# A change to a kernel

A Trainium2 kernel in Tile for eight cores. Each change is traced through the code before it is run; then its result is given, and at the end why.

## The inputs

From the reference program:

~~~python
D_MODEL = 1024
BATCH = 1
SEQ = 512
DEPTH = 2
CTX_LEN = 256
GRID_W = 64
POOL_WIDTH = D_MODEL // 4
POOL_WINDOWS = (2, 4, 8, 16)
POOL_GROUP = POOL_WIDTH // len(POOL_WINDOWS)
SGU_WIDTH = D_MODEL // 4
SGU_HEADS = 4
SGU_HEAD_DIM = SGU_WIDTH // SGU_HEADS
SGU_CHUNK = 128
ATTN_WIDTH = D_MODEL - POOL_WIDTH - SGU_WIDTH
HEAD_DIM = 64
N_HEADS = ATTN_WIDTH // HEAD_DIM
N_KV_HEADS = 2
KV_GROUP = N_HEADS // N_KV_HEADS
KV_WIDTH = N_KV_HEADS * HEAD_DIM
Q_BLOCK = 128
ROPE_THETA = 10000.0
ROPE_AXIS_FREQS = HEAD_DIM // 4
MIX_WIDTH = POOL_WIDTH + SGU_WIDTH + ATTN_WIDTH
OFF_POOL = 0
OFF_U = OFF_POOL + POOL_WIDTH
OFF_V = OFF_U + SGU_WIDTH
OFF_Q = OFF_V + SGU_WIDTH
OFF_K = OFF_Q + ATTN_WIDTH
OFF_VAL = OFF_K + KV_WIDTH
IN_WIDTH = OFF_VAL + KV_WIDTH
N_EXPERTS = 16
EXPERT_FF = D_MODEL
EC_CAPACITY_FACTOR = 2
DN_ALPHA = (2 * DEPTH) ** 0.25
DN_BETA = (8 * DEPTH) ** -0.25
LN_EPS = 1e-6
kernel_name = "hybrid_pool_sgu_gqa_ec_moe_deepnorm"
~~~

The reference program's inputs, by name, type and shape, before any split over the cores:

~~~text
x: bfloat16 [1, 512, 1024]
c: bfloat16 [1, 1024]
ctx: bfloat16 [1, 256, 1024]
c_ctx: bfloat16 [1024]
w_mod: bfloat16 [2, 1024, 6144]
b_mod: bfloat16 [2, 6144]
w_in: bfloat16 [2, 1024, 1536]
pool_w: bfloat16 [2, 4, 64, 64]
pool_scale: bfloat16 [2, 256]
sgu_g: bfloat16 [2, 4, 64]
sgu_w: bfloat16 [2, 4, 128, 128]
sgu_b: bfloat16 [2, 4, 128]
q_g: bfloat16 [2, 64]
k_g: bfloat16 [2, 64]
w_out: bfloat16 [2, 1024, 1024]
ln1_g: bfloat16 [2, 1024]
ln1_b: bfloat16 [2, 1024]
w_router: bfloat16 [2, 1024, 16]
w1: bfloat16 [2, 16, 1024, 1024]
w3: bfloat16 [2, 16, 1024, 1024]
w2: bfloat16 [2, 16, 1024, 1024]
ln2_g: bfloat16 [2, 1024]
ln2_b: bfloat16 [2, 1024]
~~~

## The kernel

This version passes the check below. Parts that the changes do not touch are left out, as marked.

~~~python
import numpy as np
import ml_dtypes
import concourse.bass as bass
import concourse.tile as tile
from concourse import mybir
F32, BF, I32 = mybir.dt.float32, mybir.dt.bfloat16, mybir.dt.int32
ACTF, ALU = mybir.ActivationFunctionType, mybir.AluOpType
AX = mybir.AxisListType
G8 = [list(range(8))]
ALPHA = 4.0 ** 0.25
EPS = 1e-6
ALL = ("core_a", "core_b", "hbm")
def input_shard_spec():
    return {
        "x": (None, ALL, None),
        "ctx": (None, ALL, None),
        "w1": (None, ALL, None, None),
        "w3": (None, ALL, None, None),
        "w2": (None, ALL, None, None),
    }
NB = 1024 + 256 + 96 + 768
def _per_core_consts():
# ... lines 23 to 26 left out
    for c in range(8):
        for nm, L, n, off, ni in (("x", 512, 64, 0, 4), ("c", 256, 32, 1024, 2)):
            b = np.zeros((128, ni, 4, n), np.float32)
            for i in range(ni):
# ... lines 31 to 37 left out
            out[c, :, off:off + ni * 4 * n] = b.reshape(128, -1)
# ... lines 39 to 42 left out
        for i in range(6):
            for j in range(128):
                R, p = j // 16, j % 16
                if i < 4 and R // 2 == c // 2:
                    out[c, (R % 2) * 64 + i * 16 + p, 1376 + i * 128 + j] = 1
                if i >= 4 and R // 4 == c // 4:
                    out[c, (R % 4) * 32 + (i - 4) * 16 + p, 1376 + i * 128 + j] = 1
# ... lines 50 to 68 left out
def kernel(tc, ins, outs):
    nc = tc.nc
    V, S, P, T = nc.vector, nc.scalar, nc.gpsimd, nc.tensor
    pc_np, rope_np = _per_core_consts()
    cb_np, cf_np = _shared_consts()
    pc_d = nc.inline_tensor(pc_np, name="pc_consts")
# ... lines 75 to 82 left out
    pid = nc.partition_id()
    from contextlib import ExitStack
    es = ExitStack()
    with es:
        cp = es.enter_context(tc.sbuf_pool(name="cp", bufs=1))
        ew = es.enter_context(tc.sbuf_pool(name="ew", bufs=6))
        wk = es.enter_context(tc.sbuf_pool(name="wk", bufs=1))
        w2p = es.enter_context(tc.sbuf_pool(name="w2p", bufs=2))
        pb = es.enter_context(tc.psum_pool(name="pb", bufs=2))
        psm = es.enter_context(tc.psum_pool(name="psm", bufs=2))
        ptp = es.enter_context(tc.psum_pool(name="ptp", bufs=2))
        def big():
            return pb.tile([128, 1024], F32, name="big")
        def sm():
            return psm.tile([128, 512], F32, name="sm")
        def tpt():
            return ptp.tile([128, 1024], BF, name="tpt")
        def gather(dst, src, pat, kind="repeat"):
            with tc.collective(replica_groups=G8, shared_outs=[dst], sems=1) as cc:
                (recv,) = cc.sems
                inc = cc.remote_dma_broadcast_einops(dst, src, remote_sem=recv, sizes=({"p": 16} if "(i p)" in pat or "(S p)" in pat or "(R p)" in pat else None), **{kind: pat})
                return cc.wait_inc(recv, inc, acquire=[dst])
        es.enter_context(tc.manual_schedule())
        DEP = mybir.DependencyInfo(mybir.DependencyClass.Sync, mybir.DependencyReason.DATA)
        def ld(out, in_, after=None, **kw):
            d = nc.sync.dma_start(out=out, in_=in_, **kw)
            if after is not None:
                tc.add_manual_dep(d.ins, after.ins.name, DEP, reason="keeps the exchange window free of weight loads")
            return d
# ... lines 112 to 114 left out
        def load_wma(l, after=None):
            src = ins["w_mod"][l, :, bass.ds(pid * 256, 256)].rearrange("(p k) n -> p k n", p=128)
            for h in range(2):
                ld(wm[l][:, 4 * h:4 * h + 4, 0:256], src[:, 4 * h:4 * h + 4, :], after)
        def load_wmb(l, after=None):
            src = ins["w_mod"][l, :, bass.ds(pid * 512 + 2048, 512)].rearrange("(p k) n -> p k n", p=128)
            for h in range(2):
                ld(wm[l][:, 4 * h:4 * h + 4, 256:768], src[:, 4 * h:4 * h + 4, :], after)
        def load_win(l, hb, after=None, hs=range(4)):
            src = ins["w_in"][l].rearrange("(k p) n -> p k n", p=128)
# ... lines 125 to 127 left out
            for h in hs:
                ld(t[:, 2 * h:2 * h + 2, :], src[:, 2 * h:2 * h + 2, hb * 768:(hb + 1) * 768], after)
        def load_wout(l, after=None, parts=(0, 1)):
            if l not in wout:
                wout[l] = ew.tile([128, 8, 1024], BF, name="wout", tag="ew")
            t = wout[l]
            w = ins["w_out"][l]
            for h in range(2):
                if 0 in parts:
                    ld(t[:, 2 * h:2 * h + 2, :], w[h * 256:h * 256 + 256, :].rearrange("(k p) n -> p k n", p=128), after)
            for h in range(2):
                if 1 in parts:
                    ld(t[h * 64:h * 64 + 64, 4:8, :], w[512 + h * 256:768 + h * 256, :].rearrange("(k p) n -> p k n", p=64), after)
        def load_e(l, e, nm, after=None, hs=range(4)):
            if (l, e, nm) not in EW:
                EW[l, e, nm] = ew.tile([128, 8, 1024], BF, name=f"{nm}_{l}_{e}", tag="ew")
            t = EW[l, e, nm]
            src = ins[nm][l, e].rearrange("(k p) n -> p k n", p=128)
            for h in hs:
                ld(t[:, 2 * h:2 * h + 2, :], src[:, 2 * h:2 * h + 2, :], after)
# ... lines 148 to 153 left out
        xin = wk.tile([96, 1024], BF, name="xin", tag="t2k", bufs=2)
        condr = cp.tile([128, 2, 8], BF, name="condr")
        nc.scalar.dma_start(out=condr[:, 0, :], in_=ins["c"][0, :].rearrange("(p k) -> p k", p=128))
        nc.scalar.dma_start(out=condr[:, 1, :], in_=ins["c_ctx"][:].rearrange("(p k) -> p k", p=128))
        ld(xin[0:64, :], ins["x"][0])
        ld(xin[64:96, :], ins["ctx"][0])
# ... lines 160 to 162 left out
        def load_brow(l):
            browt[l] = cp.tile([1, 768], BF, name="brow")
            ld(browt[l][:, 0:256], ins["b_mod"][l:l + 1, bass.ds(pid * 256, 256)])
            ld(browt[l][:, 256:768], ins["b_mod"][l:l + 1, bass.ds(pid * 512 + 2048, 512)])
# ... lines 167 to 171 left out
        nc.gpsimd.dma_start(out=gqk[:, :, 0, :], in_=ins["q_g"][:, :].unsqueeze(0).to_broadcast([96, 2, 64]))
        nc.gpsimd.dma_start(out=gqk[:, :, 1, :], in_=ins["k_g"][:, :].unsqueeze(0).to_broadcast([96, 2, 64]))
        rope = cp.tile([96, 128], F32, name="rope")
        nc.gpsimd.dma_start(out=rope[:], in_=rope_d[bass.ds(pid, 1), :, :].rearrange("o p n -> (o p) n"))
        ownb = cp.tile([96, 1], I32, name="ownb")
        nc.gpsimd.dma_start(out=ownb[:], in_=own_d[bass.ds(pid, 1), :, :].rearrange("o p n -> (o p) n"))
        cf = cp.tile([128, 193], F32, name="cf")
        ident, sel = cb[:, 0:128], cb[:, 128:704].rearrange("p (i m) -> p i m", i=6)
        identf, iota, slot = cf[:, 0:128], cf[:, 128:192], cf[:, 192:193]
        pc = cp.tile([128, NB], BF, name="pc")
        bandx = pc[:, 0:1024].rearrange("p (i g m) -> p i g m", i=4, g=4)
        bandc = pc[:, 1024:1280].rearrange("p (i g m) -> p i g m", i=2, g=4)
        Esel = pc[:, 1280:1376]
        perm = pc[:, 1376:2144].rearrange("p (i j) -> p i j", i=6)
        sgt = cp.tile([96, 2, 256], BF, name="sgt")
        swt = cp.tile([128, 2, 4, 128], BF, name="swt")
        sbt = cp.tile([128, 2, 4], BF, name="sbt")
# ... lines 189 to 203 stand in the diff
            ld(cf[:], cf_d[:, :], a)
        lnp = {}
        def load_ln(l, nms, after=None):
            for nm in nms:
                lnp[l, nm] = wk.tile([96, 1024], BF, name="t" + nm, tag="ln" + nm[-1])
                ld(lnp[l, nm][:], ins[nm][l:l + 1, :].to_broadcast([96, 1024]), after)
        S.preload_act_table_set("natural_log_exp_and_others")
        def warm(n):
            ps = ptp.tile([128, 512], F32, name="warm", tag="tpt")
            for _ in range(n):
                T.matmul(ps[:], onesb[:, 0:128], onesb[:, 0:512], start=True, stop=True)
        warm(10)
        sc1_ = cp.tile([128, 2, 8], F32, name="scond_e")
        V.tensor_scalar(sc1_[:], condr[:], -80.0, None, ALU.max)
        S.activation(sc1_[:], sc1_[:], ACTF.Exp, scale=-1.0)
# ... lines 219 to 223 left out
        V.tensor_copy(scr[:, :, 0:64], scond[:, :, 0:1].to_broadcast([128, 8, 64]))
        V.tensor_copy(scr[:, :, 64:96], scond[:, :, 1:2].to_broadcast([128, 8, 32]))
        mall, mrow, half = {}, {}, {}
        def mod_cols(l):
            ps = big()
            for k in range(8):
                for j in range(2):
                    T.matmul(ps[:, 2 * j:2 * j + 2], wm[l][:, k, j * 128:(j + 1) * 128], scond[:, k, :], start=(k == 0 and j == 0), stop=False)
            for j in range(2):
                T.matmul(ps[:, 2 * j:2 * j + 2], browt[l][0:1, j * 128:(j + 1) * 128], onesb[0:1, 0:2], start=False, stop=(j == 1))
            mine = cp.tile([128, 4], F32, name=f"mmine{l}")
            half["mm", l] = V.tensor_copy(mine[:], ps[:, 0:4])
            ev = cp.tile([128, 8, 4], F32, name=f"mall{l}")
            mall[l] = ev
# ... lines 238 to 248 stand in the diff
        def mod_gather(l):
            t = wk.tile([96, 8, 512], BF, name="modt")
            half["modt", l] = gather(t[:], mrow[l][:], "R p f -> S p R f")
            f = t[:].rearrange("p r n -> p (r n)")
            modt[l] = {nm: f[:, j * 1024:(j + 1) * 1024] for nm, j in (("g1", 0), ("sh2", 1), ("sc2", 2), ("g2", 3))}
        def mod_prep1(l):
            m = mall[l][:].rearrange("p r (j c) -> p (r j) c", c=2)
            SC = wk.tile([128, 8, 96], BF, name="SC")
            SH = wk.tile([128, 8, 96], BF, name="SH")
            for c, lo, n in ((0, 0, 64), (1, 64, 32)):
                V.tensor_scalar(SC[:, :, lo:lo + n], m[:, 8:16, c:c + 1].to_broadcast([128, 8, n]), 1.0, None, ALU.add)
                V.tensor_copy(SH[:, :, lo:lo + n], m[:, 0:8, c:c + 1].to_broadcast([128, 8, n]))
            return SC, SH
        sp = {}
        def prep_rope(l):
            d = sp.setdefault(l, {})
            for nm, g, sc in (("k", 1, 1.0), ("q", 0, 0.125)):
# ... lines 266 to 269 left out
                half["rope", l] = V.scalar_tensor_tensor(B[:, 32:64], rope[:, 96:128], sc, gqk[:, l, g, 0:32], ALU.mult, ALU.mult)
                d["A" + nm], d["B" + nm] = A, B
        def prep_sgu(l):
            d = sp.setdefault(l, {})
            wx = wk.tile([128, 4, 4, 64], BF, name="wx")
            d["wx"] = wx
            pq = sm()
            for h in range(4):
                T.matmul(pq[:, h * 96:(h + 1) * 96], swt[:, l, h, :], Esel, start=True, stop=True)
            wq = wk.tile([128, 4, 96], BF, name="wq")
            S.copy(wq[:].rearrange("p h m -> p (h m)"), pq[:, 0:384])
            yield
            for i0 in range(0, 4, 2):
                px = sm()
                for i in range(2):
                    T.matmul(px[:, i * 256:(i + 1) * 256], perm[:, i0 + i, :], wq[:, :, 0:64], start=True, stop=True)
                S.copy(wx[:, i0:i0 + 2].rearrange("p i h m -> p (i h m)"), px[:])
                yield
            if l == 0:
                wc = wk.tile([128, 2, 4, 32], BF, name="wc")
                pcx = sm()
                for i in range(2):
                    T.matmul(pcx[:, i * 128:(i + 1) * 128], perm[:, 4 + i, :], wq[:, :, 64:96], start=True, stop=True)
                S.copy(wc[:].rearrange("p i h m -> p (i h m)"), pcx[:, 0:256])
                d["wc"] = wc
                yield
# ... lines 296 to 302 left out
        def stats_end(n):
# ... lines 304 to 310 left out
            S.activation(rs[0:n, 0:1], mv[0:n, 2:3], ACTF.Ln, bias=epst[0:n], scale=-1.0)
            S.activation(rs[0:n, 1:2], rs[0:n, 0:1], ACTF.Exp, scale=-0.5)
# ... lines 313 to 319 left out
        HS = (slice(0, 512), slice(512, 1024))
        cur = wk.tile([96, 1024], F32, name="cur")
        def nb_T(mv, rs):
            nb = wk.tile([96, 1024], BF, name="nb", tag="t2k", bufs=2)
# ... lines 324 to 326 left out
            V.tensor_scalar(nb[:, HS[0]], cur[:, HS[0]], mv[:, 0:1], rs, ALU.subtract, ALU.mult)
            S.activation(nb[:, HS[1]], cur[:, HS[1]], ACTF.Identity, bias=nmr[:], scale=rs)
            for k in range(8):
                T.transpose(tp[:, k * 96:(k + 1) * 96], nb[:, k * 128:(k + 1) * 128], ident[0:96, 0:96])
            return tp
        sum_tile()
        for h in range(2):
            V.tensor_scalar(cur[:, HS[h]], xin[:, HS[h]], 1.0, None, ALU.mult, ALU.add, accum_out=sA[0][:, h:h + 1])
            square_half(xin[:, HS[h]], 96, h)
        nxt = stats_end(96)
        mod_cols(0)
# ... lines 338 to 344 stand in the diff
            ni = nt // 16
            d = sp.setdefault(l, {})
            SC, SH = sc_sh
            tp = tp0 if l == 0 else nb_T(*nxt)
            if l == 1:
                warm(5)
            hT = wk.tile([128, 8, 96], BF, name="hT", tag="hT")
            for h in range(2):
                ks = slice(4 * h, 4 * h + 4)
                V.tensor_tensor(hT[:, ks], tp[:, h * 384:(h + 1) * 384].rearrange("p (k t) -> p k t", k=4), SC[:, ks], ALU.mult)
                V.tensor_tensor(hT[:, ks], hT[:, ks], SH[:, ks], ALU.add)
            def zproj(c0, n, nt, pool=sm):
                ps = pool()
                for k in range(8):
                    T.matmul(ps[0:nt, 0:n], hT[:, k, 0:nt], win[l, c0 // 768][:, k, c0 % 768:c0 % 768 + n], start=(k == 0), stop=(k == 7))
                return ps
            def rope_rms(zz, nh, n, nm, outs_):
                sq = wk.tile([96, 8, 64], F32, name="ropesq", tag="u2k", bufs=4)
                S.activation(sq[0:n, 0:nh], zz, ACTF.Square)
                A, B = d["A" + nm], d["B" + nm]
                t1 = wk.tile([96, 8, 64], F32, name="ropet1", tag="u2k", bufs=4)
                t2 = wk.tile([96, 8, 64], F32, name="ropet2", tag="u2k", bufs=4)
                V.tensor_tensor(t1[0:n, 0:nh], zz, A[0:n].unsqueeze(1).to_broadcast([n, nh, 64]), ALU.mult)
                ms = wk.tile([96, 8], F32, name="ropems")
                V.tensor_reduce(ms[0:n, 0:nh], sq[0:n, 0:nh], AX.X, ALU.add)
                S.activation(ms[0:n, 0:nh], ms[0:n, 0:nh], ACTF.Ln, bias=epst[0:n], scale=1.0 / 64)
                S.activation(ms[0:n, 0:nh], ms[0:n, 0:nh], ACTF.Exp, scale=-0.5)
                V.tensor_tensor(t2[0:n, 0:nh, 0:32], zz[:, :, 32:64], B[0:n, 0:32].unsqueeze(1).to_broadcast([n, nh, 32]), ALU.mult)
                V.tensor_tensor(t2[0:n, 0:nh, 32:64], zz[:, :, 0:32], B[0:n, 32:64].unsqueeze(1).to_broadcast([n, nh, 32]), ALU.mult)
                V.tensor_tensor(t1[0:n, 0:nh], t1[0:n, 0:nh], t2[0:n, 0:nh], ALU.add)
                for o, lo, m in outs_:
                    half["rope_out", l] = V.tensor_tensor(o, t1[0:n, lo:lo + m], ms[0:n, lo:lo + m].unsqueeze(2).to_broadcast([n, m, 64]), ALU.mult)
# ... lines 377 to 387 left out
            KT = wk.tile([128, 8, 96], BF, name="KT", tag="KT")
            gather(KT[:], ktm[:], "R p f -> S p R f")
            pps = zproj(0, 256, 96)
            uvps = zproj(256, 512, 96, big)
            gv = wk.tile([96, 4, 64], F32, name="gv", tag="xg")
            gvf = gv[:].rearrange("p a b -> p (a b)")
            qr = wk.tile([96, 4, 2, 64], BF, name="qr")
            rope_rms(qps[0:nt, 0:512].rearrange("p (h d) -> p h d", h=8), 8, nt, "q",
                     [(qr[0:nt, :, g, :], 4 * g, 4) for g in range(2)])
            S.copy(payA[:, 128:384], pps[0:96, 0:256])
# ... lines 398 to 404 stand in the diff
            S.copy(usb[:], uvps[0:96, 0:512])
            gel = wk.tile([96, 512], F32, name="gel", tag="u2k", bufs=4)
            S.activation(gel[:], usb[:], ACTF.Square)
            tqv = tq[:, 0:384].rearrange("p (j t) -> p j t", j=4)
            for g in range(2):
                gs = slice(g * 64, g * 64 + 64)
                V.tensor_copy(qzx[gs, g], tqv[gs, :, 0:64])
            if l == 0:
                for g in range(2):
                    gs = slice(g * 64, g * 64 + 64)
# ... lines 415 to 418 left out
            GV = wk.tile([128, 6, 256], BF, name="GV")
            def vnorm_a():
# ... lines 421 to 425 left out
                S.activation(vrs[:], vmv[:, :, 1], ACTF.Ln, bias=epst[0:96], scale=1.0)
                S.activation(vrs[:], vrs[:], ACTF.Exp, scale=-0.5)
                V.tensor_tensor(gv[:], gv[:], vmv[:, :, 0:1].to_broadcast([96, 4, 64]), ALU.subtract)
            def vnorm_b():
                V.tensor_tensor(gv[:], gv[:], vrs[:].unsqueeze(2).to_broadcast([96, 4, 64]), ALU.mult)
                V.tensor_tensor(payV[:].rearrange("p (a b) -> p a b", a=4), gv[:], sgt[:, l, :].rearrange("p (a b) -> p a b", a=4), ALU.mult)
                half["GV", l] = gather(GV[:], payV[:], "R (i p) f -> S (R p) i f")
# ... lines 433 to 452 left out
            def exp_stage(jb):
# ... lines 454 to 457 left out
                S.activation(pr[:, 0:w], sps[:, 0:w], ACTF.Exp, bias=nm[:], scale=1.0, accum_out=ssum[:, 0:1])
# ... lines 459 to 479 left out
            def pv_stage(jb):
# ... lines 481 to 483 left out
                if g == 0:
                    ops[kind, a] = sm()
                o = ops[kind, a]
                for n, i in enumerate(idx):
                    T.matmul(o[gs, 0:128], GA[:, i, gs], pT[:, n * 128:(n + 1) * 128], start=(n == 0), stop=(n == len(idx) - 1))
# ... lines 489 to 497 left out
            def pool1():
                dps = sm()
                for g in range(4):
                    gl, gh = g % 2, g // 2
                    for i0, n_i, lo, n in segs:
                        band = bandx if i0 == 0 else bandc
                        for i in range(n_i):
                            T.matmul(dps[gl * 64:gl * 64 + 64, gh * 96 + lo:gh * 96 + lo + n],
                                          GA[:, i0 + i, 128 + g * 64:192 + g * 64], band[:, i, g, :], start=(i == 0), stop=(i == n_i - 1))
                V.tensor_copy(dT[:, :, 0:nt], dps[:, 0:192].rearrange("p (a t) -> p a t", a=2)[:, :, 0:nt])
            def pool2():
                pps2 = sm()
                for g in range(4):
                    gl, gh = g % 2, g // 2
                    gs = slice(gl * 64, gl * 64 + 64)
                    T.matmul(pps2[gs, gh * 96:gh * 96 + nt], poolwt[gs, l, gh, :], dT[gs, gh, 0:nt], start=True, stop=True)
                for gh in range(2):
                    S.activation(poolT[:, gh, 0:nt], pps2[:, gh * 96:gh * 96 + nt], ACTF.Copy, scale=d["psf"][:, gh:gh + 1])
            def sgu():
                mps = sm()
                for h in range(4):
                    hl, hh = h % 2, h // 2
                    gs = slice(hl * 64, hl * 64 + 64)
                    for i0, n_i, lo, n in segs:
                        wt = d["wx"] if i0 == 0 else d["wc"]
                        for i in range(n_i):
                            T.matmul(mps[gs, hh * 96 + lo:hh * 96 + lo + n], GV[:, i0 + i, h * 64:h * 64 + 64], wt[:, i, h, :],
                                          start=(i == 0), stop=False)
                        T.matmul(mps[gs, hh * 96 + lo:hh * 96 + lo + n], sbt[:, l, h:h + 1].to_broadcast([128, 64]), Esel[:, lo:lo + n], start=False, stop=True)
                V.tensor_tensor(sguT[:, :, 0:nt], mps[:, 0:192].rearrange("p (a t) -> p a t", a=2)[:, :, 0:nt], uT[:, :, 0:nt], ALU.mult)
            yst = {}
            def proj(kks, hs=(0, 1)):
                if "y" not in yst:
                    yst["y"] = [big(), big()]
                lts = [poolT[:, 0, 0:nt], poolT[:, 1, 0:nt], sguT[:, 0, 0:nt], sguT[:, 1, 0:nt]] + [attnT[:, j, 0:nt] for j in range(4)]
                for h in hs:
                    for kk in kks:
# ... lines 535 to 554 stand in the diff
                tu = tpt()
                for j in range(2):
                    T.transpose(tu[:, j * 96:j * 96 + nt], gu[0:nt, j * 128:(j + 1) * 128], ident[0:nt, 0:nt])
                S.copy(uT[:, :, 0:nt], tu[:, 0:192].rearrange("p (j t) -> p j t", j=2)[:, :, 0:nt])
            J = len(jobs)
            for n, jb in enumerate(jobs):
                if n + 2 < J:
                    s_stage(jobs[n + 2])
# ... lines 563 to 568 stand in the diff
                if n + 2 < J:
                    exp_stage(jobs[n + 2])
# ... lines 571 to 612 stand in the diff
                    proj(range(0, 6))
                    pv_stage(jb)
            for h in range(2):
                proj(range(6, 8), (h,))
            r = wk.tile([96, 1024], F32, name="r")
            def norm_out(lg, lb, outs_, stats=True, HS=HS):
                mv, rs = stats_end(nt)
                if stats:
                    sum_tile()
                for h in range(2):
                    V.scalar_tensor_tensor(r[0:nt, HS[h]], r[0:nt, HS[h]], mv[0:nt, 0:1], lnp[l, lg][0:nt, HS[h]], ALU.subtract, ALU.mult)
                for h in range(2):
                    V.scalar_tensor_tensor(outs_[h], r[0:nt, HS[h]], rs[0:nt], lnp[l, lb][0:nt, HS[h]], ALU.mult, ALU.add,
# ... lines 626 to 631 left out
            for h in range(2):
                V.tensor_tensor(r[0:nt, HS[h]], yps[h][0:nt, 0:512], modt[l]["g1"][0:nt, HS[h]], ALU.mult)
            for h in range(2):
                V.scalar_tensor_tensor(r[0:nt, HS[h]], cur[0:nt, HS[h]], ALPHA, r[0:nt, HS[h]], ALU.mult, ALU.add, accum_out=sA[0][0:nt, h:h + 1])
                square_half(r[0:nt, HS[h]], nt, h)
            V.tensor_scalar(modt[l]["sc2"], modt[l]["sc2"], 1.0, None, ALU.add)
            for h in norm_out("ln1_g", "ln1_b", [cur[0:nt, HS[h]] for h in range(2)]):
                pass
            mv, rs = stats_end(nt)
            h2 = wk.tile([96, 1024], BF, name="h2", tag="t2k", bufs=2)
            tmp = r
            tp = tpt()
            h2T = wk.tile([128, 8, 96], BF, name="h2T", tag="hT")
            for h in range(2):
                V.scalar_tensor_tensor(tmp[0:nt, HS[h]], cur[0:nt, HS[h]], mv[0:nt, 0:1], modt[l]["sc2"][0:nt, HS[h]], ALU.subtract, ALU.mult)
            for h in range(2):
                V.scalar_tensor_tensor(h2[0:nt, HS[h]], tmp[0:nt, HS[h]], rs[0:nt], modt[l]["sh2"][0:nt, HS[h]], ALU.mult, ALU.add)
# ... lines 649 to 654 stand in the diff
            lm = wk.tile([96, 1], F32, name="lm")
            V.tensor_reduce(lm[0:nt], lps[0:nt, 0:16], AX.X, ALU.max, negate=True)
            aff = wk.tile([96, 16], F32, name="aff")
            ls = wk.tile([96, 2], F32, name="ls")
            S.activation(aff[0:nt], lps[0:nt, 0:16], ACTF.Exp, bias=lm[0:nt], scale=1.0, accum_out=ls[0:nt, 0:1])
            V.reciprocal(ls[0:nt, 1:2], ls[0:nt, 0:1])
            V.tensor_scalar(aff[0:nt], aff[0:nt], ls[0:nt, 1:2], 1e-30, ALU.mult, ALU.max)
            affi = aff[:].bitcast(I32)
# ... lines 663 to 671 stand in the diff
            for e in range(2):
                for i in range(4):
                    T.transpose(rowx[e][:, i * 128:(i + 1) * 128], key[:, i, e:e + 1].to_broadcast([128, 128]), identf)
            if l == 0:
                rowc = [big(), big()]
                for e in range(2):
                    for i in range(2):
                        T.transpose(rowc[e][:, i * 128:(i + 1) * 128], key[:, 4 + i, e:e + 1].to_broadcast([128, 128]), identf)
            rank = [wk.tile([128, 6], F32, name=f"rank{e}") for e in range(2)]
            jk = w2p.tile([128, 768], BF, name="jk", tag="prob")
            jk2 = w2p.tile([128, 768], BF, name="jk2", tag="pn")
            for i in range(ni):
                row = rowx if i < 4 else rowc
                w = 512 if i < 4 else 256
                V.tensor_scalar(jk[:, 0:w], row[0][:, 0:w], key[:, i, 0:1], None, ALU.is_gt, ALU.add, accum_out=rank[0][:, i:i + 1])
                S.activation(jk2[:, 0:w], row[1][:, 0:w], ACTF.Sign, bias=nkey[:, i, 1:2], scale=1.0, accum_out=rank[1][:, i:i + 1])
# ... lines 688 to 692 left out
            for e in range(2):
                V.tensor_tensor(Sx[:, :, e, :], iota.unsqueeze(1).to_broadcast([128, 4, 64]), rank[e][:, 0:4].unsqueeze(2).to_broadcast([128, 4, 64]), ALU.is_equal)
                if l == 0:
                    V.tensor_tensor(Sc[:, :, e, :], iota[:, 0:32].unsqueeze(1).to_broadcast([128, 2, 32]), rank[e][:, 4:6].unsqueeze(2).to_broadcast([128, 2, 32]), ALU.is_equal)
            warm(10)
            xg = wk.tile([128, 8, 2, 96], BF, name="xg", tag="xg")
            if l == 0:
                cps = big()
                for k in range(8):
                    for i in range(2):
                        T.matmul(cps[:, k * 64:(k + 1) * 64], nall[:, 4 + i, k * 128:(k + 1) * 128], Sc[:, i].rearrange("p e r -> p (e r)"),
                                 start=(i == 0), stop=(i == 1))
                V.tensor_copy(xg[:, :, :, 64:96], cps[:, 0:512].rearrange("p (k e r) -> p k e r", k=8, e=2))
            for kh in range(2):
                xps = sm()
                for k in range(4):
                    for i in range(4):
                        T.matmul(xps[:, k * 128:(k + 1) * 128], nall[:, i, (4 * kh + k) * 128:(4 * kh + k + 1) * 128], Sx[:, i].rearrange("p e r -> p (e r)"),
                                 start=(i == 0), stop=(i == 3))
# ... lines 712 to 727 stand in the diff
                    V.tensor_copy(rkb[:, 0:ni, e], rank[e][:, 0:ni])
                ts_ = tpt()
                T.transpose(ts_[0:2 * ni, 0:128], rkb[:, 0:ni].rearrange("p i e -> p (i e)"), ident)
                rkT = wk.tile([12, 128], BF, name="rkT")
                S.copy(rkT[0:2 * ni], ts_[0:2 * ni, 0:128])
                ownr = wk.tile([12, 8, 16], BF, name="ownr")
                gather(ownr[0:2 * ni], rkT[0:2 * ni], "R q (S p) -> S q R p", "rearrange")
                keyb = wk.tile([128, 6, 2], BF, name="keyb")
                V.tensor_copy(keyb[:, 0:ni], key[:, 0:ni])
                gps = sm()
# ... lines 738 to 747 left out
            for e in range(2):
                for hb in range(2):
                    hp = big()
                    for o, nm in ((0, "w1"), (512, "w3")):
# ... lines 752 to 761 left out
                    S.activation(sl[:, :, 0:nt], sl[:, :, 0:nt], ACTF.Exp, scale=-1.0)
                    S.activation(sl[:, :, 0:nt], sl[:, :, 0:nt], ACTF.Ln, bias=onef[:], scale=1.0)
                    S.activation(sl[:, :, 0:nt], sl[:, :, 0:nt], ACTF.Exp, scale=-1.0)
                    V.tensor_tensor(sl[:, :, 0:nt], v1, sl[:, :, 0:nt], ALU.mult)
                    V.tensor_tensor(hid[e][:, hb * 4:hb * 4 + 4, 0:nt], sl[:, :, 0:nt], v3, ALU.mult)
                    if l == 0 and (e, hb) == (0, 0):
                        prep_rope(1)
            g2 = modt[l]["g2"]
            yp = {}
            pat = dict(repeat="R p f -> S p R f")
            if l == 0:
                load_win(1, 1, a)
                Y = [wk.tile([96, 1024], BF, name=f"Y{e}", tag="u2k", bufs=4) for e in range(2)]
# ... lines 775 to 788 stand in the diff
                for e in range(2):
                    for i in range(ni):
                        q = 2 * i + e
                        if l == 0:
                            ps_, o = (slice(0, 64), e * 512 + i * 128) if i < 4 else (slice(64, 96), e * 512 + i * 128 - 512)
                        else:
                            ps_, o = slice(e * 64, e * 64 + 64), i * 128
                        T.matmul(rb[ps_, o:o + 128], ident[0:2 * ni, q:q + 1].to_broadcast([2 * ni, ps_.stop - ps_.start]),
                                 ownr[0:2 * ni].rearrange("q r p -> q (r p)"), start=True, stop=True)
                blocks = [(slice(0, 64), e, 4, 0) for e in range(2)] + [(slice(64, 96), e, 2, 64) for e in range(2)] if l == 0 else [(slice(0, 128), 0, 4, 0)]
# ... lines 799 to 801 left out
            def combine(h, e, Yt, **se):
                for R in range(8):
                    T.matmul(mps2[h][0:nt, 0:512], own1h[:, e, R, 0:nt] if l else own1h[0:96, e, R, :], Yt(R),
                             start=(R == 0 and se["start"]), stop=(R == 7 and se["stop"]))
            def residual(h):
                V.scalar_tensor_tensor(r[0:nt, HS[h]], cur[0:nt, HS[h]], ALPHA, mps2[h][0:nt, 0:512], ALU.mult, ALU.add, accum_out=sA[0][0:nt, h:h + 1])
                square_half(r[0:nt, HS[h]], nt, h)
            sum_tile()
            down(0, 0)
            if l == 0:
                down(1, 0)
                scale(0, 0)
                scale(1, 0)
                own_slots()
                down(0, 1)
                scale(0, 1)
                ev1 = mod_cols(1)
                down(1, 1)
                scale(1, 1)
                outs_y = [Yg0[:], Yg1[:, 0], Yg1[:, 1], ev1[0][:]]
                srcs = [Y[0][:], Y[1][:, HS[0]], Y[1][:, HS[1]], ev1[1][:]]
                with tc.collective(replica_groups=G8, shared_outs=outs_y, sems=4) as cc:
                    inc = [0] * 4
                    def send(n):
                        inc[n] = cc.remote_dma_broadcast_einops(outs_y[n], srcs[n], remote_sem=cc.sems[n], **pat)
                    def arrive(n):
                        return cc.wait_inc(cc.sems[n], inc[n], acquire=[outs_y[n]])
# ... lines 829 to 835 left out
                    half["rec", l] = arrive(2)
                for _ in prep_sgu(1):
                    pass
                sc_sh = mod_prep1(1)
                mps2 = [big(), big()]
                for h in range(2):
                    combine(h, 0, lambda R: Yg0[:, R, HS[h]], start=True, stop=False)
                for h in range(2):
                    combine(h, 1, lambda R: Yg1[:, h, R, :], start=False, stop=True)
                    residual(h)
            else:
# ... lines 847 to 861 stand in the diff
                    residual(h)
            if l == 0:
                a = half["rec", 0]
                load_wmb(1, a)
                wout[1] = ew.tile([128, 8, 1024], BF, name="wout", tag="ew")
                load_win(1, 0, a)
                mr = mod_rows(1)
                load_wout(1, a)
                load_ln(1, ("ln1_g", "ln1_b"), a)
                for h in norm_out("ln2_g", "ln2_b", [cur[0:nt, HS[h]] for h in range(2)]):
                    pass
                nxt = stats_end(96)
                mr()
                mod_gather(1)
                warm(14)
            else:
                fin = wk.tile([64, 1024], BF, name="fin", tag="t2k", bufs=2)
# ... lines 879 to 882 left out
                for h in norm_out("ln2_g", "ln2_b", [fin[0:nt, c] for c in CUT], stats=False, HS=CUT):
                    gather(oa[h], fin[:, CUT[h]], "R (p i) f -> S (R p) i f")
                for h in range(2):
                    nc.sync.dma_start(out=ov[:, :, CUT[h]], in_=oa[h])
~~~

## The check

Each version is built for the chip and then run in the instruction-level simulator with its race detector on. The run must end, and the outputs must be finite and agree with the reference within bounds. A version can fail by a data race, a semaphore race, a deadlock, NaN or inf, wrong values, a read of memory that it has not written, or a refusal by the build. The simulator fills memory that was never written with NaN and refuses most reads of bytes that still belong to an earlier tile. Tile gives a tile its slot at its first write; tiles of one tag take their slots in the order in which the code first writes them, while other ready work may be reordered; a deadlock over slots is found when the kernel is built. The race detector takes semaphore waits and drains, with what follows from them, as order. Queue order serves between TensorE's matmuls and transposes, except in the row-tile case below; on another engine it does not order a compute instruction's write after an earlier compute instruction's read, whatever the distance. It also counts as data races, when nothing orders them, two engines on one PSUM bank and 32-partition quadrant, reads included; two matmuls from different row tiles of one tiling mode into one bank and quadrant; and two Pool instructions in which different Q7 cores both read or both write the same 16 partitions, the cores being counted from each operand's start partition. A wait on an engine's compute instruction covers its earlier compute instructions. Most reads of SBUF or PSUM bytes last written under another tensor's name are refused, padding included.

## Change 1, to the kernel above

~~~diff
--- before.py
+++ after.py
@@ -189,15 +189,15 @@
         poolwt = cp.tile([128, 2, 2, 64], BF, name="poolwt")
         pst = cp.tile([128, 2, 2], BF, name="pst")
         wrt = cp.tile([128, 2, 8, 16], BF, name="wrt")
-        def load_params():
-            ld(pc[:], pc_d[bass.ds(pid, 1), :, :].rearrange("o p n -> (o p) n"))
-            ld(sgt[:], ins["sgu_g"][:, :, :].rearrange("l h d -> l (h d)").unsqueeze(0).to_broadcast([96, 2, 256]))
-            ld(swt[:], ins["sgu_w"][:, :, :, :].rearrange("l h p q -> p l h q"))
-            ld(sbt[:], ins["sgu_b"][:, :, :].rearrange("l h p -> p l h"), allow_slow_non_contiguous=True)
+        def load_params(a):
+            ld(pc[:], pc_d[bass.ds(pid, 1), :, :].rearrange("o p n -> (o p) n"), a)
+            ld(sgt[:], ins["sgu_g"][:, :, :].rearrange("l h d -> l (h d)").unsqueeze(0).to_broadcast([96, 2, 256]), a)
+            ld(swt[:], ins["sgu_w"][:, :, :, :].rearrange("l h p q -> p l h q"), a)
+            ld(sbt[:], ins["sgu_b"][:, :, :].rearrange("l h p -> p l h"), a, allow_slow_non_contiguous=True)
             for gl in range(2):
                 for l in range(2):
-                    ld(poolwt[gl * 64:gl * 64 + 64, l, :, :], ins["pool_w"][l].rearrange("(gh gl) c o -> gl c gh o", gl=2)[gl])
-            ld(pst[:], ins["pool_scale"][:, :].rearrange("l (k p) -> p l k", p=128), allow_slow_non_contiguous=True)
+                    ld(poolwt[gl * 64:gl * 64 + 64, l, :, :], ins["pool_w"][l].rearrange("(gh gl) c o -> gl c gh o", gl=2)[gl], a)
+            ld(pst[:], ins["pool_scale"][:, :].rearrange("l (k p) -> p l k", p=128), a, allow_slow_non_contiguous=True)
         def load_params2(a):
             for l in range(2):
                 ld(wrt[:, l], ins["w_router"][l].rearrange("(k p) e -> p k e", p=128), a)
@@ -238,11 +238,14 @@
             if l == 0:
                 gather(ev[:], mine[:], "R p f -> S p R f")
             return ev, mine
-        def mod_rows(l):
-            mrow[l] = wk.tile([96, 512], BF, name="mrow")
-            ps = sm()
-            for k in range(8):
+        def mod_rows(l, part=None, ps=None):
+            if part in (None, 0):
+                mrow[l] = wk.tile([96, 512], BF, name="mrow")
+                ps = sm()
+            for k in {None: range(8), 0: range(4), 1: range(4, 8)}[part]:
                 T.matmul(ps[0:96, 0:512], scr[:, k, :], wm[l][:, k, 256:768], start=(k == 0), stop=False)
+            if part == 0:
+                return ps
             T.matmul(ps[0:96, 0:512], onesb[0:1, 0:96], browt[l][0:1, 256:768], start=False, stop=True)
             return lambda: S.copy(mrow[l][:], ps[0:96, 0:512])
         modt = {}
@@ -338,7 +341,7 @@
         tp0 = nb_T(*nxt)
         prep_rope(0)
         load_win(0, 0, half["rope", 0])
-        load_params()
+        load_wmb(0)
         sc_sh = mod_prep1(0)
         for l in range(2):
             nt = 96 if l == 0 else 64
@@ -398,7 +401,10 @@
             usb = wk.tile([96, 512], F32, name="usb", tag="u2k", bufs=4)
             GA = wk.tile([128, 6, 384], BF, name="GA", tag="b12")
             half["GA", l] = gather(GA[:], payA[:], "R (i p) f -> S (R p) i f")
-            warm(3)
+            if l == 0:
+                mps0 = mod_rows(0, 0)
+            else:
+                warm(3)
             tq = tpt()
             for j in range(4):
                 T.transpose(tq[:, j * 96:j * 96 + nt], qr[0:nt, j].rearrange("p g d -> p (g d)"), ident[0:nt, 0:nt])
@@ -535,20 +541,23 @@
                         T.matmul(yst["y"][h][0:nt, 0:512], lts[kk], wout[l][:, kk, HS[h]], start=(kk == 0), stop=(kk == 7))
             s_stage(jobs[0])
             s_stage(jobs[1])
-            warm(4)
+            if l == 0:
+                mr0 = mod_rows(0, 1, mps0)
+            else:
+                warm(4)
             red_stage(jobs[0])
             exp_stage(jobs[0])
             red_stage(jobs[1])
             exp_stage(jobs[1])
+            if l == 0:
+                mr0()
+                mod_gather(0)
             V.scalar_tensor_tensor(gel[:], gel[:], 22.363855, usb[:], ALU.add, ALU.mult)
             V.tensor_scalar(gel[:], gel[:], -600.0, None, ALU.max)
-            d["psf"] = wk.tile([128, 2], F32, name="psf")
-            V.tensor_copy(d["psf"][:], pst[:, l, :])
             pn_stage(jobs[0])
             S.activation(gel[:], gel[:], ACTF.Exp, scale=-0.0713548162726)
             S.activation(gel[:], gel[:], ACTF.Ln, bias=onef[0:96], scale=1.0)
             S.activation(gel[:], gel[:], ACTF.Exp, scale=-1.0)
-            pool1()
             gu = wk.tile([96, 256], BF, name="gu")
             uT = wk.tile([128, 2, 96], BF, name="uT")
             def u_T():
@@ -563,6 +572,26 @@
                 t_stage(jb)
                 if n + 2 < J:
                     red_stage(jobs[n + 2])
+                if n == 1:
+                    vnorm_b()
+                    psg = prep_sgu(0) if l == 0 else iter(())
+                    a = half["GA", l]
+                    if l == 0:
+                        load_params(half["rope_out", 0])
+                        load_params2(half["rope_out", 0])
+                        load_ln(0, ("ln1_g", "ln1_b"), half["rope_out", 0])
+                        a = half["GV", l]
+                        load_wout(0, a)
+                        load_e(0, 0, "w1", a)
+                        load_e(0, 0, "w3", a)
+                        load_e(0, 1, "w1", a)
+                        load_e(0, 1, "w3", a, (0,))
+                    else:
+                        load_e(1, 0, "w1", a)
+                        a = half["GV", l]
+                        load_e(l, 0, "w3", a)
+                        load_e(l, 1, "w1", a)
+                        load_e(l, 1, "w3", a)
                 pt_stage(jb, V if n % 3 == 2 else S)
                 if n + 1 < J:
                     pn_stage(jobs[n + 1])
@@ -571,42 +600,19 @@
                 if n == 0:
                     vnorm_a()
                     V.tensor_tensor(gu[:], usb[:, 0:256], gel[:, 0:256], ALU.mult)
-                    vnorm_b()
-                    psg = prep_sgu(0) if l == 0 else iter(())
-                if n == 0:
-                    a = half["GA", l]
-                    if l == 0:
-                        load_params2(half["rope_out", 0])
-                        load_ln(0, ("ln1_g", "ln1_b"), half["rope_out", 0])
-                        load_wmb(0, a)
-                        load_wout(0, a, (0,))
-                    else:
-                        load_e(1, 0, "w1", a)
-                    a = half["GV", l]
-                    if l == 0:
-                        load_wout(0, a, (1,))
-                        load_e(0, 0, "w1", a, (0, 1))
-                    else:
-                        load_e(l, 0, "w3", a)
-                        load_e(l, 1, "w1", a)
-                        load_e(l, 1, "w3", a)
-                if n == 1 and l == 0:
-                    mr0()
-                    mod_gather(0)
-                    a = half["modt", l]
-                    load_e(0, 0, "w1", a, (2, 3))
-                    load_e(0, 0, "w3", a)
-                    load_e(0, 1, "w1", a)
+                    pool1()
                 if n >= 1:
                     pv_stage(jobs[n - 1])
-                if n == 0:
+                if n == 1:
+                    d["psf"] = wk.tile([128, 2], F32, name="psf")
+                    V.tensor_copy(d["psf"][:], pst[:, l, :])
                     pool2()
-                if n == 1:
                     u_T()
-                next(psg, None)
-                if n == 0 and l == 0:
-                    warm(6)
-                    mr0 = mod_rows(0)
+                    next(psg, None)
+                if n >= 1:
+                    next(psg, None)
+                if l == 1 and n < 2:
+                    warm(4)
                 if n == J - 2:
                     sgu()
                 if n == J - 1:
@@ -649,6 +655,7 @@
                 for k in range(4 * h, 4 * h + 4):
                     T.transpose(tp[:, k * 96:k * 96 + nt], h2[0:nt, k * 128:(k + 1) * 128], ident[0:nt, 0:nt])
                 S.copy(h2T[:, 4 * h:4 * h + 4, 0:nt], tp[:, h * 384:(h + 1) * 384].rearrange("p (k t) -> p k t", k=4)[:, :, 0:nt])
+            load_ln(l, ("ln2_g", "ln2_b"))
             lps = sm()
             for k in range(8):
                 T.matmul(lps[0:nt, 0:16], h2T[:, k, 0:nt], wrt[:, l, k, :], start=(k == 0), stop=(k == 7))
@@ -663,9 +670,15 @@
             V.tensor_scalar(affi[0:nt], affi[0:nt], -512, None, ALU.bitwise_and)
             V.tensor_tensor(affi[0:nt], affi[0:nt], ownb[0:nt].to_broadcast([nt, 16]), ALU.bitwise_or)
             key = wk.tile([128, 6, 2], F32, name="key")
-            gather(key[:, 0:ni], aff[0:nt], "R (i p) (S e) -> S (R p) i e", "rearrange")
             nall = wk.tile([128, 6, 1024], BF, name="nall", tag="b12")
-            half["nall", l] = gather(nall[:, 0:ni], h2[0:nt], "R (i p) f -> S (R p) i f")
+            outs_n = [nall[:, 0:ni, HS[0]], key[:, 0:ni], nall[:, 0:ni, HS[1]]]
+            with tc.collective(replica_groups=G8, shared_outs=outs_n, sems=3) as cc:
+                tok = dict(repeat="R (i p) f -> S (R p) i f", sizes={"p": 16})
+                inc = [cc.remote_dma_broadcast_einops(outs_n[0], h2[0:nt, HS[0]], remote_sem=cc.sems[0], **tok),
+                       cc.remote_dma_broadcast_einops(outs_n[1], aff[0:nt], remote_sem=cc.sems[1], rearrange="R (i p) (S e) -> S (R p) i e", sizes={"p": 16}),
+                       cc.remote_dma_broadcast_einops(outs_n[2], h2[0:nt, HS[1]], remote_sem=cc.sems[2], **tok)]
+                for n in (1, 0, 2):
+                    half["nall", l] = cc.wait_inc(cc.sems[n], inc[n], acquire=[outs_n[n]])
             nkey = wk.tile([128, 6, 2], F32, name="nkey")
             V.tensor_scalar(nkey[:, 0:ni], key[:, 0:ni], -1.0, None, ALU.mult)
             rowx = [sm(), sm()]
@@ -712,16 +725,13 @@
                 (S.copy if kh == 0 else V.tensor_copy)(xg[:, 4 * kh:4 * kh + 4, :, 0:64], xps[:, :].rearrange("p (k e r) -> p k e r", k=4, e=2))
             a = half["nall", l]
             if l == 0:
-                load_e(l, 1, "w3", a)
+                load_e(l, 1, "w3", a, (1, 2, 3))
                 alloc_wm(1)
             load_e(l, 0, "w2", a)
             load_e(l, 1, "w2", a)
             if l == 0:
                 load_wma(1, a)
                 load_brow(1)
-            load_ln(l, ("ln2_g", "ln2_b"), a)
-            if l == 0:
-                pass
             def gates():
                 rkb = wk.tile([128, 6, 2], BF, name="rkb")
                 for e in range(2):
@@ -775,14 +785,14 @@
                 Yg0 = ew.tile([96, 8, 1024], BF, name="Yg0", tag="ew", padded_shape=[128, 8, 1024])
                 Yg1 = ew.tile([96, 2, 8, 512], BF, name="Yg1", tag="ew", padded_shape=[128, 2, 8, 512])
             else:
-                Y = [wk.tile([128, 512], BF, name=f"Yx{h}", tag="u2k", bufs=4) for h in range(2)]
+                Y = wk.tile([128, 1024], BF, name="Yx", tag="u2k", bufs=4)
                 Yg = ew.tile([128, 2, 8, 512], BF, name="Yg", tag="ew")
             def down(h, e):
                 yp[h, e] = sm()
                 for f in range(8):
                     T.matmul(yp[h, e][0:nt, 0:512], hid[e][:, f, 0:nt], EW[l, e, "w2"][:, f, HS[h]], start=(f == 0), stop=(f == 7))
             def scale(h, e):
-                o = Y[e][0:96, HS[h]] if l == 0 else Y[h][e * 64:e * 64 + 64, :]
+                o = Y[e][0:96, HS[h]] if l == 0 else Y[e * 64:e * 64 + 64, HS[h]]
                 V.scalar_tensor_tensor(o, yp[h, e][0:nt, 0:512], gate[0:nt, e:e + 1], g2[0:nt, HS[h]], ALU.mult, ALU.mult)
             def own_slots():
                 rb = big()
@@ -847,15 +857,17 @@
                 own_slots()
                 down(1, 0)
                 scale(0, 0)
+                scale(1, 0)
                 down(0, 1)
-                scale(1, 0)
                 scale(0, 1)
                 down(1, 1)
                 scale(1, 1)
-                with tc.collective(replica_groups=G8, shared_outs=[Yg[:, 0], Yg[:, 1]], sems=2) as cc:
-                    inc = [cc.remote_dma_broadcast_einops(Yg[:, h], Y[h][:], remote_sem=cc.sems[h], **pat) for h in range(2)]
-                    for h in range(2):
-                        cc.wait_inc(cc.sems[h], inc[h], acquire=[Yg[:, h]])
+                outs_y = [Yg[0:64, 0], Yg[0:64, 1], Yg[64:128, 0], Yg[64:128, 1]]
+                with tc.collective(replica_groups=G8, shared_outs=outs_y, sems=4) as cc:
+                    inc = [cc.remote_dma_broadcast_einops(outs_y[n], Y[n // 2 * 64:n // 2 * 64 + 64, HS[n % 2]], remote_sem=cc.sems[n], **pat) for n in range(4)]
+                    for n in (0, 2, 1, 3):
+                        cc.wait_inc(cc.sems[n], inc[n], acquire=[outs_y[n]])
+                warm(6)
                 mps2 = [big(), big()]
                 for h in range(2):
                     combine(h, 0, lambda R: Yg[:, h, R, :], start=True, stop=True)
~~~

### Trace

1. The diff, hunk by hunk.
   - `load_params(a)`: the loads of `pc`, `sgt`, `swt`, `sbt`, `poolwt`, `pst` gain a dependency argument.
   - `mod_rows(l, part, ps)`: the k loop is cut into 0..3 and 4..7, with one `sm()` bank held across both parts.
   - After `prep_rope(0)`: `load_params()` is removed and `load_wmb(0)` stands in its place.
   - Before `tq`: layer 0 runs `mod_rows(0, 0)` in place of `warm(3)`.
   - After the first two `s_stage` calls: part 1, then `mr0()` and `mod_gather(0)`. `psf` and `pool1()` leave this place.
   - Job loop, upper: a new `n == 1` block with `vnorm_b`, `prep_sgu`, `load_params` and the weight loads.
   - Job loop, lower: `pool1()` goes to `n == 0`; `psf` and `pool2` go to `n == 1`, where `u_T` stands already.
   - `load_ln` for ln2 is earlier. `nall`/`key` become one collective with three semaphores. `w3` of expert 1 loads its first piece early.
   - Layer 1's `Y` becomes one [128, 1024] tile, sent as four pieces on four semaphores.

2. Split `mod_rows`. For part 0 the loop gives k = 0, 1, 2, 3 with `start=(k == 0)`, then returns `ps`. For part 1, k = 4..7 run with start False, and the `browt` matmul stops the group. Does a second `start` fall into that bank while the group is open? `ps` is one [128, 512] F32 tile, which is 2048 bytes, a whole bank, and two live tiles do not share one. The printed matmuls between the parts write the `tq` transposes, in another pool. The body of `s_stage` is left out. In the old order `mr0` was also open over `s_stage(jobs[3])`, so an open `sm` tile beside that stage is no new combination. `mrow[0]` is written by the lambda's `S.copy`, and `mod_gather(0)` follows it. This closes on the printed lines.

3. `load_wmb(0)`. It writes `wm[0][:, :, 256:768]`, and `mod_rows(0, 0)` reads those columns later in the code. `browt[0]` was needed already by `mod_cols(0)`. The writer precedes the reader, so the RAW dependency is drawn.

4. Who writes `pc` now? The only printed writer is `ld(pc[:], pc_d[bass.ds(pid, 1), ...], a)` in `load_params`. The call after `prep_rope(0)` is deleted. The one remaining call is `load_params(half["rope_out", 0])`, under `if n == 1:` and `if l == 0:`. A call in an unprinted, unchanged line would carry no argument, and `a` has no default, so no hidden call can exist in a version that builds.

5. Readers of `pc`, by hand for layer 0. `bandx = pc[:, 0:1024]...` and `bandc = pc[:, 1024:1280]...` are views of that tile.
   - n = 0: `s_stage(jobs[2])`, `t_stage`, `red_stage`; the test `n == 1` is false, so no load; `pt_stage`, `pn_stage(jobs[1])`, `exp_stage(jobs[2])`; then under `n == 0`: `vnorm_a()`, the `gu` multiply, `pool1()`.
   - `pool1()` runs `T.matmul(dps[...], GA[:, i0 + i, 128 + g * 64:192 + g * 64], band[:, i, g, :], ...)`. Its first trip is g = 0, i0 = 0, i = 0, with `bandx[:, 0, 0, :]` as moving operand, which is `pc` columns 0 to 63. The last is g = 3 over `bandc`.
   - n = 1: only here does `load_params` issue the DMA into `pc`.

   Could Tile place the load before the matmul? Dependencies come from access history in the order in which the code emits instructions. When the matmul is traced, `pc` has no write in that history, so no RAW edge exists. The later DMA becomes a write after the read, so it is ordered behind the matmul. `es.enter_context(tc.manual_schedule())` adds nothing that would turn this round. The DMA's own dependency on `rope_out` holds it later, never earlier. So the matmul reads 1280 columns of a `bufs=1` tile that has had no first write, and hence no bytes of its own.

6. Can the values come from elsewhere? `pc` is in pool `cp` with one allocation and no memset among the printed lines. Layer 1 would find it loaded, but layer 0 runs first. The read stands as one of memory never written.

7. The same test for `sgt`. In the `n == 1` block the first statement is `vnorm_b()`, whose second instruction is `V.tensor_tensor(payV..., gv[:], sgt[:, l, :]..., ALU.mult)`. `load_params`, which holds `ld(sgt[:], ...)`, stands a few lines below. For l = 0 this is a second read before the first write, on VectorE. Before the change both readers came after `load_params()`.

8. The other parameters.
   - `swt`, `Esel` and `perm` are read as `prep_sgu(0)` is advanced. The generator body starts only at the first `next(psg, None)`, lower in trip n = 1, after the loads.
   - `pst` is read by the `psf` copy at n = 1, after the load. `poolwt` is read in `pool2()`, also at n = 1.
   - `sbt` is read in `sgu()` at n = J - 2. J's value is left out.

   These are behind their writers.

9. Router exchange. `outs_n` holds `nall` columns 0..511, `key`, and `nall` columns 512..1023. Each send increments its own `cc.sems[n]` and each `wait_inc` names the same index, in order 1, 0, 2. Can a wait be met by another send's increments? No semaphore is shared. `half["nall", l]` ends as the wait for piece 2, the last on that list.

10. Layer 1's `Y`. A [128, 1024] BF tile is 2048 bytes per partition, the size of `ropesq` (8 × 64 × 4) in the same `u2k` tag. `scale(h, e)` writes partitions 64e..64e+63, columns `HS[h]`. Send n reads partitions from 64 × (n // 2) and half n % 2: (0,0), (0,1), (1,0), (1,1), all written by the four `scale` calls. The destinations `Yg[0:64, h]` and `Yg[64:128, h]` together cover the 128 partitions that `combine` reads. All four waits precede it.

11. `load_ln(l, ("ln2_g", "ln2_b"))` reuses tags `ln_g` and `ln_b` with one slot. The ln1 readers are in `norm_out`, earlier in the code, so the new write follows them. For `w3` of expert 1, piece (0,) plus (1, 2, 3) covers all four pieces of the tile.

12. Weighing. The semaphore, bank and tag changes close on the printed lines. Two reads do not: `pool1()` on `pc` at n = 0, and `vnorm_b()` on `sgt` at n = 1, both in layer 0 and both on every schedule, since the writers are emitted later. The `pc` read comes first. If it were allowed through, NaN fill would spread into `dps`, but the read of an unwritten tile is itself the earlier failure. The forecast is a refused read of memory never written.

Verdict before the run: it reads memory that it has not written, or goes out of bounds (chance of passing: 3 in 100).

### Result

The version read memory that it had not written, or went out of bounds.

~~~text
concourse.bass_interp.WorkerFailure: Worker process crashed during simulation: 2 (exit code 1), 3 (exit code 1), 4 (exit code 1), 5 (exit code 1), 6 (exit code 1), 7 (exit code 1), 8 (exit code 1)
Worker 2 raised RuntimeError: Attempt to read data for sbuf tensor pc_157 (id: 19) accessed memory that's uninitialized
(The other workers' errors are in this exception's `raised`, and on stderr.)
~~~

## Trying a fix

Steps 4, 5 and 7 found it: `pc_157` is the one-slot tile `pc`, and layer 0's `pool1()` at n = 0 reads its `bandx` and `bandc` columns before `load_params` at n = 1. `sgt` in `vnorm_b()` has the same slip. One call ahead of the job loop, still behind `half["rope_out", 0]`, serves both.

~~~diff
--- before.py
+++ after.py
@@ -551,4 +551,5 @@
             exp_stage(jobs[1])
             if l == 0:
+                load_params(half["rope_out", 0])
                 mr0()
                 mod_gather(0)
@@ -578,5 +579,4 @@
                     a = half["GA", l]
                     if l == 0:
-                        load_params(half["rope_out", 0])
                         load_params2(half["rope_out", 0])
                         load_ln(0, ("ln1_g", "ln1_b"), half["rope_out", 0])
~~~

The writes of `pc` and `sgt` now precede `pool1()` and `vnorm_b()`, so both reads wait for their loads; the other parameters move earlier too. Every tile involved has its own place in `cp`, so no slot changes. The dependency that the loads carry is on a Vector result already emitted, so it closes no cycle. The remaining risk is a fault hidden behind the first, in the split exchanges, the partition-64 sends or the early `w3` slot. Chance of passing: 82 in 100.

The patched version passed the check.

The run confirms that the patched version makes no refused read of unwritten bytes, and that the exchange, `Y` and slot changes pass together; none of these hunks, nor the `sgt` read, was tested alone. It was not run on a chip. The patch cures the fault. It gives up holding the parameter loads back to n = 1, while the dependency on `half["rope_out", 0]` stays. Before `mps0 = mod_rows(0, 0)` the call would also precede both readers.

## Why change 1 failed

Tile draws dependencies from the accesses in the order in which the code emits them, so a matmul traced before any write of its tile waits for no load, and the later DMA is ordered behind it as a write after a read. Before the change, `load_params()` stood after `prep_rope(0)`, ahead of every printed reader. A chip would be harmed too, since the matmul would use whatever bytes SBUF held; not run.

The trace in hindsight. The forecast was right, and by the real cause. Steps 4 and 5 decided it and hold.

One detail is false: step 11 names the tags `ln_g` and `ln_b`, but `tag="ln" + nm[-1]` gives `lng` and `lnb`; its conclusion does not depend on the names. Step 2 also says too much when it ends that the split "closes on the printed lines", and step 12 repeats this for the bank changes: the body of `s_stage` is left out. The old order is no full precedent either, since there the matmul group was already stopped before `s_stage(jobs[3])`, while the split leaves it unfinished over two `s_stage` calls.

The failing result confirms that `pc` was read unwritten. It does not test step 7's second fault, the `sgt` read in `vnorm_b()`, because the run stopped earlier. The patched version mends both with one call, so its pass does not show that second fault by itself. Steps 2 and 8 left `s_stage` and J open, both in left-out lines; the pass shows that the patched version meets no fault there.

To carry over. When a change delays a load of constants and also moves their readers, walk the loop trip by trip and check, for each tile the load fills, that its write is emitted before the first read. In straight-line code, Tile by itself draws no dependency of a read on a write that the code emits later.
